# A change to a kernel

A Trainium2 kernel in Tile for eight cores. Each change is traced through the code before it is run; then its result is given, and at the end why.

## The inputs

From the reference program:

~~~python
D_MODEL = 1024
BATCH = 1
SEQ = 256
DEPTH = 2
CHUNK = 64
EPS = 1e-6
F_MIN = 1e-6
DKA = 128
HA = D_MODEL // DKA
WA = HA * DKA
HB = 8
DKB = D_MODEL // HB
DVB = 2 * DKB
WB_QK = HB * DKB
WB_V = HB * DVB
ROPE_BASE = 10000.0
RET_GN_EPS = 1e-5
NC = 64
HC = D_MODEL // NC
WC = HC * NC
W_LORA = 64
A_LORA = 64
RWKV_GN_EPS = 64e-5
C_SHIFT = 3 * WC + 2 * W_LORA + 2 * A_LORA
IN_SIZES = (WA, WA, WA, WA, WA,
            WB_QK, WB_QK, WB_V, WB_V,
            C_SHIFT, WC,
            3 * D_MODEL)
IN_OFFSETS = tuple(int(v) for v in np.cumsum(IN_SIZES)[:-1])
N_IN = int(sum(IN_SIZES))
kernel_name = "hybrid_hgrn2_retention_rwkv7_bidir"
_first_inputs = setup_float32
_narrow_inputs = setup_float32
~~~

The reference program's inputs, by name, type and shape, before any split over the cores:

~~~text
x: bfloat16 [1, 256, 1024]
norm_g: bfloat16 [2, 1024]
w_in: bfloat16 [2, 1024, 18688]
hgrn_lb_logits: bfloat16 [2, 2, 1024]
hgrn_norm_g: bfloat16 [2, 8, 128]
ret_norm_g: bfloat16 [2, 8, 256]
ret_norm_b: bfloat16 [2, 8, 256]
rwkv_mu: bfloat16 [2, 2, 3328]
rwkv_w0: bfloat16 [2, 2, 1024]
rwkv_w_lora_b: bfloat16 [2, 2, 64, 1024]
rwkv_a0: bfloat16 [2, 2, 1024]
rwkv_a_lora_b: bfloat16 [2, 2, 64, 1024]
rwkv_k_k: bfloat16 [2, 1024]
rwkv_k_a: bfloat16 [2, 1024]
rwkv_r_k: bfloat16 [2, 1024]
rwkv_ln_g: bfloat16 [2, 16, 64]
rwkv_ln_b: bfloat16 [2, 16, 64]
w_branch_a: bfloat16 [2, 1024, 1024]
w_branch_b: bfloat16 [2, 2048, 1024]
w_branch_c: bfloat16 [2, 1024, 1024]
w_out: bfloat16 [2, 1024, 1024]
final_norm_g: bfloat16 [1024]
~~~

## The kernel

This version passes the check below. Parts that the changes do not touch are left out, as marked.

~~~python
import numpy as np
from concourse import mybir
import concourse.bass as bass
A = mybir.AluOpType
F = mybir.ActivationFunctionType
BF = mybir.dt.bfloat16
F32 = mybir.dt.float32
U16 = mybir.dt.uint16
D = 1024
T = 256
OFF_A = 0
OFF_B = 5120
OFF_C = 5120 + 6144
OFF_CG = OFF_C + 3328
OFF_M = OFF_CG + 1024
KAP = float(np.exp(-0.5))
GRP = [list(range(8))]
def input_shard_spec():
    return {}
def _bf(x):
    import ml_dtypes
    return np.ascontiguousarray(np.asarray(x, np.float32)).astype(ml_dtypes.bfloat16)
# ... lines 23 to 39 left out
    for li, hs in enumerate((16, 8)):
# ... lines 41 to 58 left out
def kernel(tc, ins, outs):
    nc = tc.nc
    V_, S_, G_, PE_ = nc.vector, nc.scalar, nc.gpsimd, nc.tensor
# ... lines 62 to 65 left out
    with es:
        cp = es.enter_context(tc.sbuf_pool(name="cp", bufs=1))
# ... lines 68 to 73 left out
        def sb(shape, dt=BF, tag=None, pool=None):
            uid[0] += 1
            return (pool or sp).tile(list(shape), dt, name=f"{tag}_{uid[0]}", tag=tag)
        def _ps(pool, nm, shape, dt):
            uid[0] += 1
            return pool.tile(list(shape), dt, name=f"{nm}_{uid[0]}", tag=nm)
        def ps(shape, dt=F32):
            return _ps(pc_, "pc", shape, dt)
        def psa(shape, dt=F32):
            return _ps(pa_, "pa", shape, dt)
        def psj(shape, dt=F32):
            return _ps(pj, "pj", shape, dt)
        NOS = mybir.DependencyInfo(mybir.DependencyClass.NoSync, mybir.DependencyReason.DATA)
        tab = {"load": None, "ops": []}
        def raw(i):
            return getattr(i, "ins", i)
        def act(dst, src, f, **kw):
            i = raw(S_.activation(dst, src, f, **kw))
            if f not in (F.Copy, F.Square, F.Identity):
                if tab["load"] is not None:
                    tc.add_manual_dep(i, tab["load"].name, NOS, reason="table order")
                tab["ops"].append(i)
            return i
        def table(name):
            p = raw(S_.preload_act_table_set(name))
            for o in tab["ops"]:
                tc.add_manual_dep(p, o.name, NOS, reason="table order")
            if tab["load"] is not None and not tab["ops"]:
                tc.add_manual_dep(p, tab["load"].name, NOS, reason="table order")
            tab["load"], tab["ops"] = p, []
# ... lines 104 to 109 left out
        own = ds(pid * 128, 128)
        def weight_tiles():
            return dict(c=sb([128, 8, 640], BF, "wc", wp), a=sb([128, 8, 512], BF, "wa", wp),
                        t=sb([128, 8, 384], BF, "wt", wp), b=sb([128, 8, 512], BF, "wb", wp),
                        m=sb([128, 8, 512], BF, "wm", wp), br=sb([128, 32, 128], BF, "wbr", wp),
                        o=sb([128, 8, 128], BF, "wo", wp))
        def weight_loads(l, w):
            wv = ins["w_in"][l].rearrange("(kk p) n -> p kk n", p=128)
            def ld(dst, off, n=128, mul=128):
                nc.sync.dma_start(out=dst, in_=wv[:, :, ds(pid * mul + off, n)] if mul else wv[:, :, off:off + n])
            ld(w["c"][:, :, 384:640], OFF_C + 3072, 256, 0)
            yield
            ld(w["c"][:, :, 128:256], OFF_C + 1024)
            yield
            ld(w["c"][:, :, 0:128], OFF_C)
            yield
            ld(w["c"][:, :, 256:384], OFF_C + 2048)
            yield
            ld(w["a"][:, :, 128:256], OFF_A + 1024)
            yield
            ld(w["a"][:, :, 256:384], OFF_A + 2048)
            yield
            ld(w["a"][:, :, 0:128], OFF_A)
            yield
            ld(w["t"][:, :, 0:128], OFF_A + 3072)
            yield
            ld(w["t"][:, :, 128:384], OFF_B + 2048, 256, 256)
            yield
            ld(w["b"][:, :, 0:128], OFF_B)
            yield
            ld(w["b"][:, :, 128:256], OFF_B + 1024)
            yield
            ld(w["a"][:, :, 384:512], OFF_A + 4096)
            yield
            ld(w["b"][:, :, 256:512], OFF_B + 4096, 256, 256)
            yield
            ld(w["m"][:, :, 0:128], OFF_CG)
            yield
            for i in range(3):
                ld(w["m"][:, :, 128 + 128 * i:256 + 128 * i], OFF_M + 1024 * i)
                yield
            for j, (nm, nk) in enumerate((("w_branch_a", 8), ("w_branch_b", 16), ("w_branch_c", 8))):
                k0 = (0, 8, 24)[j]
                nc.sync.dma_start(out=w["br"][:, k0:k0 + nk, :], in_=ins[nm][l].rearrange("(kk p) n -> p kk n", p=128)[:, :, own])
                yield
            nc.sync.dma_start(out=w["o"][:], in_=ins["w_out"][l].rearrange("(kk p) n -> p kk n", p=128)[:, :, own])
            yield
        W = [weight_tiles(), None]
        wl0 = weight_loads(0, W[0])
        def const(name, dt, shape, eng=None):
            t = nc.inline_tensor(hc[name], name=f"c_{name}")
            u = sb(shape, dt, f"k_{name}", cp)
            (eng or nc.sync).dma_start(out=u[:], in_=t[:, :])
            return u
        rows = sb([16, 20, 128], BF, "vrows", cp)
        vidx = {}
        nslot = [0]
        def vload(name, src, n, k=1):
            i = nslot[0]
            for j in range(k):
                vidx[name if k == 1 else f"{name}{j}"] = i + j
            nslot[0] += k
            (nc.sync if name in ("ng", "mu") else nc.gpsimd).dma_start(out=rows[0:n, i:i + k, :] if k > 1 else rows[0:n, i, :], in_=src)
        next(wl0)
        ident = const("ident", BF, [128, 128])
# ... lines 175 to 193 left out
        for nm in ("rwkv_k_k", "rwkv_k_a", "rwkv_r_k"):
            vload(nm, ins[nm][:, own], 2)
        bones = const("bones", BF, [128, 128])
        next(wl0)
        cenm = const("cenm", BF, [128, 128])
        cmask = const("cmask", U16, [128, 256])
        cmask4 = cmask[:].rearrange("p (d m t) -> p d m t", d=2, m=2)
        next(wl0)
        next(wl0)
        for nm in ("rwkv_ln_g", "rwkv_ln_b", "hgrn_norm_g"):
            vload(nm, ins[nm].rearrange("l h n -> l (h n)")[:, own], 2)
        next(wl0)
        for nm in ("ret_norm_g", "ret_norm_b"):
            vload(nm, ins[nm].rearrange("l h n -> l (h n)").rearrange("l (c n) -> l c n", n=128)[:, ds(pid * 2, 2), :], 2, 2)
        vload("fg", ins["final_norm_g"].rearrange("(a n) -> a n", a=1)[:, own], 1)
        next(wl0)
        next(wl0)
        amask = const("amask", BF, [128, 128])
# ... lines 212 to 215 left out
        dret = sb([128, 512], BF, "k_dret", cp)
        nc.sync.dma_start(out=dret[:], in_=dtab[ds(pid * 128, 128), :])
        next(wl0)
        x_mine = sb([128, 2, 128], BF, "x_mine", cp)
        nc.sync.dma_start(out=x_mine[:], in_=xr[:, :, own])
        for _ in wl0:
            pass
        ones = sb([128, 128], BF, "ones", cp)
        V_.memset(ones[:], 1.0)
        onesf = sb([128, 256], F32, "onesf", cp)
        V_.memset(onesf[:], 1.0)
# ... lines 227 to 231 left out
        Pt = sb([128, 5, 258], BF, "Pt", cp)
# ... lines 233 to 235 left out
        pfa = sb([128, 2, 258], F32, "pfa", cp)
        G_.memset(pfa[:], 0.0)
        NT0_ = sb([128, 2, 4, 64], BF, "NTZ", cp)
        G_.memset(NT0_[:], 0.0)
        SK = [sb([128, 2, 4, 64], BF, f"SK{k}", cp) for k in range(3)]
        for k in range(3):
            G_.memset(SK[k][:], 0.0)
        smk = sb([128, 6, 2, 32], BF, "smk", cp)
        G_.memset(smk[:], 0.0)
        N0 = sb([128, 2, 4, 64], BF, "NZ", cp)
        G_.memset(N0[:], 0.0)
        Nb = [sb([128, 2, 4, 64], BF, f"Nb{z}", cp) for z in range(2)]
        NPb = [sb([128, 2, 4, 2, 64], BF, f"NPb{z}", cp) for z in range(2)]
        msg = sb([128, 264], BF, "msg", cp)
        V_.memset(msg[:], 0.0)
        def rsqrt(dst, src, scale, eps, tag="rsq_t"):
            t = sb(src.shape, F32, tag)
            act(t[:], src, F.Ln, bias=epst[eps][:], scale=scale)
            act(dst, t[:], F.Exp, scale=-0.5)
        wz = sb([128, 256], BF, "wz", cp)
        V_.memset(wz[:], 0.0)
        def warm(n, rhs):
            t = ps([128, 256])
            for _ in range(n):
                PE_.matmul(t[:], lhsT=wz[:, 0:128], rhs=rhs, start=True, stop=True)
        warm(22, wz[:])
        ss0 = sb([128, 2], F32, "ss0")
        scr = sb([128, 1024], BF, "T3")
        scr2 = sb([128, 1024], BF, "T1")
        act(scr[:], x_tok[:, 0, :], F.Square, accum_out=ss0[:, 0:1])
        V_.scalar_tensor_tensor(scr2[:], x_tok[:, 1, :], 1.0, x_tok[:, 1, :], A.mult, A.mult, accum_out=ss0[:, 1:2])
        rs0 = sb([128, 2], F32, "rs0")
        rsqrt(rs0[:], ss0[:], 1.0 / D, 1e-6)
        table("sigmoid_and_others")
        dgr = sb([128, 2, 128], BF, "dgr")
        for b in range(2):
            V_.tensor_scalar(dgr[:, b, :], ident[:], rs0[:, b:b + 1], None, A.mult)
        vec = sb([128, 20, 16], F32, "vec", cp)
        def vprep(s0, s1, n):
            vps = psa([128, s1 - s0, n], BF)
            for s in range(s0, s1):
                PE_.transpose(vps[:, s - s0, :], rows[0:n, s, :], ident[0:n, 0:n])
            V_.tensor_copy(vec[:, s0:s1, 0:n], vps[:])
        def vc(name, off=0):
            i = vidx[name]
            return vec[:, i, off:off + 1]
        vprep(0, 1, 16)
        hT = sb([128, 8, 256], BF, "hT")
        for kk in range(8):
# ... lines 285 to 288 left out
                V_.tensor_scalar(hT[:, kk, :], tp[:], vc("ng", kk), None, A.mult)
# ... lines 290 to 299 left out
        dg = [sb([128, 5, 3, 128], BF, f"dg{l}", cp) for l in range(2)]
        def make_dg(l, eng):
            for i in (3, 4, 1, 0, 2):
                eng.tensor_scalar(dg[l][:, i, 0, :], ident[:], muc[:, i, l:l + 1], None, A.mult)
                eng.tensor_scalar(dg[l][:, i, 1, :], ident[:], vc(f"mu{i}", 2 * l), None, A.mult)
                eng.tensor_scalar(dg[l][:, i, 2, :], ident[:], vc(f"mu{i}", 2 * l + 1), None, A.mult)
        make_dg(0, V_)
        make_dg(1, G_)
        HP = [slice(0, 64), slice(64, 128)]
        rest = {}
        def late_consts():
            vprep(8, 9, 4)
            vprep(9, 12, 2)
            lbl = vidx["hgrn_lb_logits"]
            lbv = sb([128, 2, 2], F32, "lbv", cp)
            oml = sb([128, 2, 2], F32, "oml", cp)
            noml = sb([128, 2, 2], F32, "noml", cp)
            fml = sb([128, 2, 2], F32, "fml", cp)
            V_.memset(lbv[:], 0.0)
            lbd = sb([128, 2], F32, "lbd", cp)
            V_.tensor_sub(lbd[:], vec[:, lbl, 2:4], vec[:, lbl, 0:2])
            act(lbv[:, 1, :], lbd[:], F.Sigmoid)
            V_.tensor_scalar(oml[:], lbv[:], -1.0, 1.0, A.mult, A.add)
            V_.tensor_scalar(noml[:], lbv[:], 1.0, -1.0, A.mult, A.add)
            V_.tensor_scalar(fml[:], lbv[:], -1.0, 1e-6, A.mult, A.add)
            nka = sb([128, 2], F32, "nka", cp)
            V_.tensor_scalar(nka[:], vec[:, vidx["rwkv_k_a"], 0:2], -1.0, None, A.mult)
            idb = sb([128, 64], BF, "idb", cp)
            for h in range(2):
                V_.tensor_copy(idb[HP[h], :], ident[HP[h], HP[h]])
            swp = sb([128, 128], BF, "swp", cp)
            V_.tensor_copy(swp[:, 0:64], ident[:, 64:128])
            V_.tensor_copy(swp[:, 64:128], ident[:, 0:64])
            rest.update(lbv=lbv, oml=oml, noml=noml, fml=fml, nka=nka, swp=swp, idb=idb)
        def late_vec():
            n2 = nslot[0] - 1
            vprep(12, n2, 2)
            vprep(n2, n2 + 1, 1)
        def late_x():
            xps = psj([128, 256], BF)
            for b in range(2):
                PE_.transpose(xps[:, b * 128:(b + 1) * 128], x_mine[:, b, :], ident[:])
            xo = sb([128, 256], F32, "xown", cp)
            V_.tensor_copy(xo[:], xps[:])
            rest["xown"] = xo
        def gather(dst, src, pat):
            with tc.collective(replica_groups=GRP, shared_outs=[dst], sems=1) as cc:
                (recv,) = cc.sems
                cc.remote_dma_broadcast_einops(dst, src, remote_sem=recv, repeat=pat)
                cc.wait_inc(recv, 16, acquire=[dst])
        def mmh(o, lhsT, rhs, h, start=True, stop=True):
            PE_.matmul(o, lhsT=lhsT, rhs=rhs, start=start, stop=stop, tile_position=(64 * h, 64 * h))
        def layer(l, hT):
            w = W[l]
            R = {}
            gate = [None] * 7
            R["gate"] = gate
            def proj(dst, wt, c0):
                for kk in range(8):
                    PE_.matmul(dst, lhsT=wt[:, kk, c0:c0 + 128], rhs=hT[:, kk, :], start=kk == 0, stop=kk == 7)
            def projg(dst, wt, c0):
                for kk in range(8):
                    PE_.matmul(dst, lhsT=wt[:, kk, c0:c0 + 128], rhs=hT[:, kk, :], start=kk == 0, stop=kk == 7)
                    yield 131
            def shift(dst, i):
                PE_.matmul(dst, lhsT=dg[l][:, i, 0, :], rhs=Pt[:, i, 1:257], start=True, stop=False)
                PE_.matmul(dst, lhsT=dg[l][:, i, 1, :], rhs=Pt[:, i, 0:256], start=False, stop=False)
                PE_.matmul(dst, lhsT=dg[l][:, i, 2, :], rhs=Pt[:, i, 2:258], start=False, stop=True)
            def gate_part(k, sp_, i0):
                n = len(sp_)
                b = psj([128, n, 256])
                for j, (g, c0) in enumerate(sp_):
                    yield from projg(b[:, j, :], w[g], c0)
                gx = sb([128, n, 256], BF, f"gx{k % 2}")
# ... lines 374 to 401 left out
            def upto(g, n):
                for _ in range(n):
                    c_ = next(g, None)
                    if c_ is None:
                        return
                    yield c_
            def background():
# ... lines 409 to 414 left out
                def sig(q):
                    act(sf[:, q], xa[:, q], F.Exp, scale=-1.0)
                    act(sf[:, q], sf[:, q], F.Ln, bias=epst[1.0][:])
                    act(sf[:, q], sf[:, q], F.Exp, scale=-1.0)
# ... lines 419 to 423 left out
                QK = sb([128, 3, 256], BF, "QK")
# ... lines 425 to 434 left out
                X = {}
# ... lines 436 to 480 left out
                SD = psa([128, 6, 2, 32])
                def sd_level(li, s):
                    for d in range(2):
                        for g in range(8):
                            q, b = g % 4, g // 4
                            gs = slice(32 * g, 32 * g + 32)
                            lt, rt = (X[s][:, d, gs], X[s][:, d, gs]) if s else (xk[:, d, gs], xq[:, d, gs])
                            PE_.matmul(SD[32 * q:32 * q + 32, 2 * li + d, b, :], lhsT=lt, rhs=rt, start=True, stop=True, tile_position=(0, 32 * q))
                        yield 220
# ... lines 490 to 526 left out
                GB = sb([128, 2, 256], BF, "GB")
                HB = sb([128, 2, 256], BF, "HB")
# ... lines 529 to 532 left out
                GA = sb([128, 256], BF, "GA")
                V_.tensor_scalar(GA[:], gate[0], vc("hgrn_norm_g", l), None, A.mult)
                ST = psa([128, 2, 256])
# ... lines 536 to 585 left out
            BG = background()
            debt = [0]
            hp = [None]
            def fg(on):
                if on:
                    hp[0] = tc.high_priority(offset=4000)
                    hp[0].__enter__()
                else:
                    hp[0].__exit__(None, None, None)
                    hp[0] = None
            def bg(ns):
                fg(False)
                debt[0] += ns
                while debt[0] > 0:
                    c_ = next(BG, None)
                    if c_ is None:
                        debt[0] = 0
                        break
                    debt[0] -= c_
                fg(True)
            def ck(c):
                return slice(64 * c, 64 * c + 64)
            def chain_c():
                b0 = psj([128, 2, 256])
                proj(b0[:, 0, :], w["c"], 384)
                S_.activation(Pt[:, 3, 1:257], b0[:, 0, :], F.Copy)
                proj(b0[:, 1, :], w["c"], 512)
                V_.tensor_copy(Pt[:, 4, 1:257], b0[:, 1, :])
                s34 = ps([128, 2, 256])
                shift(s34[:, 0, :], 3)
                th = sb([128, 256], BF, "th")
                act(th[:], s34[:, 0, :], F.Tanh)
                b1 = psj([128, 2, 256])
                proj(b1[:, 1, :], w["c"], 128)
                V_.tensor_copy(Pt[:, 1, 1:257], b1[:, 1, :])
                shift(s34[:, 1, :], 4)
                ac = sb([128, 256], BF, "ac")
                V_.tensor_copy(ac[:], s34[:, 1, :])
                LW = ps([128, 2, 256])
                for d in range(2):
                    PE_.matmul(LW[:, d, :], lhsT=wlb[:, l, d, :], rhs=th[:], start=True, stop=True)
                sw = sb([128, 2, 256], F32, "sw")
                ca = sb([128, 2, 256], BF, "ca")
                for d in range(2):
                    act(sw[:, d, :], LW[:, d, :], F.Sigmoid, bias=vc("rwkv_w0", 2 * l + d))
                bm = sb([128, 2, 2], F32, "bm")
                for d in range(2):
                    V_.tensor_tensor_scan(pfc[:, d, 1:257], onesf[:], sw[:, d, :], 0.0, A.mult, A.add)
                V_.tensor_scalar(bm[:, 0, :], pfc[:, :, 128:129].rearrange("p d o -> p (d o)"), KAP, None, A.mult)
                V_.tensor_scalar(bm[:, 1, :], pfc[:, :, 128:129].rearrange("p d o -> p (d o)"), -KAP, None, A.mult)
                s10 = ps([128, 2, 256])
                shift(s10[:, 1, :], 1)
                LA = ps([128, 2, 256])
                for d in range(2):
                    PE_.matmul(LA[:, d, :], lhsT=alb[:, l, d, :], rhs=ac[:], start=True, stop=True)
                for d in range(2):
                    act(ca[:, d, :], LA[:, d, :], F.Sigmoid, bias=na0[:, 2 * l + d:2 * l + d + 1], scale=-1.0)
                if l == 0:
                    late_consts()
                table("natural_log_exp_and_others")
                kkr = sb([128, 256], BF, "kkr")
                V_.tensor_scalar(kkr[:], s10[:, 1, :], vc("rwkv_k_k", l), None, A.mult)
                sqk = sb([128, 256], BF, "sqk")
                S_.activation(sqk[:], s10[:, 1, :], F.Square, scale=vc("rwkv_k_k", l))
                kbf = sb([128, 256], BF, "kbf")
                S_.activation(kbf[:], s10[:, 1, :], F.Copy)
                proj(b1[:, 0, :], w["c"], 0)
                V_.tensor_copy(Pt[:, 0, 1:257], b1[:, 0, :])
                ssk = ps([128, 256])
                PE_.matmul(ssk[:], lhsT=bones[:], rhs=sqk[:], start=True, stop=True)
                inv = sb([128, 256], BF, "invk")
                rsqrt(inv[:], ssk[:], 1.0, 1e-12, "rsqk")
                EE = sb([128, 2, 2, 258], BF, "EE")
                for d, s in ((0, 1), (0, 0), (1, 0), (1, 1)):
                    act(EE[:, d, s, 0:257], pfc[:, d, 0:257], F.Exp, scale=KAP if s else -KAP, bias=bm[:, s, d:d + 1])
                b2 = psj([128, 256])
                proj(b2[:], w["c"], 256)
                V_.tensor_copy(Pt[:, 2, 1:257], b2[:])
                shift(s10[:, 0, :], 0)
                rbf = sb([128, 256], BF, "rbf")
                S_.activation(rbf[:], s10[:, 0, :], F.Copy)
                BKD = sb([128, 2, 2, 256], BF, "BKD")
# ... lines 668 to 673 left out
                XBK = sb([128, 2, 2, 256], BF, "XBK")
                XZR = sb([128, 2, 2, 256], BF, "XZR")
                EK = [EE[:, 0, 1, 1:257], EE[:, 1, 0, 0:256]]
                EZ = [EE[:, 0, 0, 0:256], EE[:, 1, 1, 1:257]]
                ER = [EE[:, 0, 0, 1:257], EE[:, 1, 1, 0:256]]
# ... lines 679 to 700 left out
                vfm = sb([128, 256], BF, "vfm")
# ... lines 702 to 704 left out
                def zr_scores(k):
                    q = ps([128, 2, 4, 64])
                    m, z = ((1, 0), (0, 1), (1, 1))[k]
                    for d in range(2):
                        for c in range(4):
                            for h in range(2):
                                mmh(q[HP[h], d, c, :], XBK[HP[h], d, m, ck(c)], XZR[HP[h], d, z, ck(c)], h)
                    V_.copy_predicated(SK[k][:], cmask4[:, :, z:z + 1, :].to_broadcast([128, 2, 4, 64]), q[:])
                N, NT, NP = N0, NT0_, NPb[1]
                for j in range(6):
# ... lines 715 to 717 left out
                    for d in range(2):
# ... lines 719 to 746 left out
                        else:
                            p2 = ps([128, 4, 64])
                            for c in range(4):
                                for h in range(2):
                                    mmh(p2[HP[h], c, :], N[HP[h], d, c, :], NP[HP[h], d, c, 1, :], h)
                            V_.tensor_tensor(NPn[:, d, :, 1, :], p2[:], NP[:, d, :, 1, :], A.add)
                        if d == 0:
                            if j in (1, 2, 3):
                                zr_scores(j - 1)
                                pass
                        else:
                            if j == 2:
                                vt = ps([128, 4, 64], BF)
                                for c in range(4):
                                    for h in range(2):
                                        PE_.transpose(vt[HP[h], c, :], vfm[HP[h], ck(c)], ident[HP[h], HP[h]], tile_position=(64 * h, 64 * h))
                                vtk = sb([128, 4, 64], BF, "vtk")
                                S_.activation(vtk[:], vt[:], F.Copy)
                            if j == 4:
                                xt_ps = ps([128, 2, 2, 3, 64], BF)
                                for dd in range(2):
                                    for m in range(2):
                                        for s in range(3):
                                            c = s if dd == 0 else 3 - s
                                            for h in range(2):
                                                PE_.transpose(xt_ps[HP[h], dd, m, s, :], XBK[HP[h], dd, m, ck(c)], ident[HP[h], HP[h]], tile_position=(64 * h, 64 * h))
                                XT = sb([128, 2, 2, 3, 64], BF, "XT")
                                for dd in range(2):
                                    S_.activation(XT[:, dd], xt_ps[:, dd], F.Copy)
                            bg(1900)
                    N, NP = Nn, NPn
# ... lines 778 to 785 left out
                KZ, BR, KR = SK
                def cc_(s, d):
                    return s if d == 0 else 3 - s
                U = sb([128, 4, 2, 64], BF, "U")
                Ss = [None] * 3
                oc = [None, None]
                def o_terms(c):
                    sf_, sb_ = c, 3 - c
                    t = [(vtk, (c,), KR[:, 0], None), (vtk, (c,), KR[:, 1], None), (U, (sf_, 0), BR[:, 0], None), (U, (sb_, 1), BR[:, 1], None)]
                    if sf_ > 0:
                        t.append((Ss[sf_ - 1], (0,), None, 0))
                    if sb_ > 0:
                        t.append((Ss[sb_ - 1], (1,), None, 1))
                    if c == 0:
                        t[3], t[-1] = t[-1], t[3]
                    if c == 3:
                        t[2], t[-1] = t[-1], t[2]
                    return t
                def o_mm(c, k0, k1):
                    ts = o_terms(c)
                    for k in range(k0, min(k1, len(ts))):
                        a_, ix, sc_, d = ts[k]
                        for h in range(2):
                            rhs = XZR[HP[h], d, 1, ck(c)] if sc_ is None else sc_[HP[h], c, :]
                            mmh(oc[c // 2][HP[h], (c % 2) * 64:(c % 2) * 64 + 64], a_[(HP[h],) + ix + (slice(0, 64),)], rhs, h, k == 0, k == len(ts) - 1)
                for s in range(4):
# ... lines 812 to 814 left out
                    B = ps([128, 3, 2, 64])
# ... lines 816 to 832 left out
                    if s < 3:
# ... lines 834 to 841 left out
                        else:
                            V_.tensor_tensor(Ss[s][:], B[:, 2], Ss[s - 1][:], A.add)
                        bg(450)
                    else:
                        o_mm(0, 0, 4)
                        o_mm(3, 0, 4)
                        bps = ps([128, 256])
                        PE_.matmul(bps[:], lhsT=bones[:], rhs=qq[:], start=True, stop=True)
                        bon = sb([128, 256], BF, "bon")
                        V_.tensor_tensor(bon[:], bps[:], vfm[:], A.mult)
                        o_mm(0, 4, 9)
                        o_mm(3, 4, 9)
                ob = sb([128, 256], BF, "ob")
                V_.tensor_copy(ob[:, 0:128], oc[0][:])
                S_.activation(ob[:, 128:256], oc[1][:], F.Copy)
                bg(400)
                GC = sb([128, 256], BF, "GC")
                V_.tensor_scalar(GC[:], gate[3], vc("rwkv_ln_g", l), None, A.mult)
                HC = sb([128, 256], BF, "HC")
                V_.scalar_tensor_tensor(HC[:], bon[:], vc("rwkv_ln_b", l), gate[3], A.add, A.mult)
                cps = ps([128, 256])
                PE_.matmul(cps[:], lhsT=cenm[:], rhs=ob[:], start=True, stop=True)
                sq = sb([128, 256], BF, "sqc")
                S_.activation(sq[:], cps[:], F.Square)
                cg = sb([128, 256], BF, "cgc")
                V_.tensor_tensor(cg[:], cps[:], GC[:], A.mult)
                bg(400)
                vps = ps([128, 256])
                PE_.matmul(vps[:], lhsT=bones[:], rhs=sq[:], start=True, stop=True)
                rst = sb([128, 256], BF, "rstc")
                rsqrt(rst[:], vps[:], 1.0 / 64, 64e-5)
                y1 = sb([128, 256], BF, "yc1")
                V_.tensor_tensor(y1[:], cg[:], rst[:], A.mult)
                yc = sb([128, 256], BF, "yc")
                V_.tensor_tensor(yc[:], y1[:], HC[:], A.add)
                return yc
            yg = {"a": sb([128, 8, 256], BF, "T1"), "b": sb([128, 8, 512], BF, "ygb"), "c": sb([128, 8, 256], BF, "T2")}
            with tc.collective(replica_groups=GRP, shared_outs=[yg[k][:] for k in "bac"], sems=3) as cc:
                csem = dict(zip("bac", cc.sems))
                def send(k, src):
                    cc.remote_dma_broadcast_einops(yg[k][:], src, remote_sem=csem[k], repeat="R p f -> S p R f")
                    cc.wait_inc(csem[k], 16, acquire=[yg[k][:]])
                R["send"] = send
                fg(True)
                yc = chain_c()
                send("c", yc[:])
                fg(False)
                for _ in BG:
                    pass
            if l == 0:
                late_x()
                W[1] = weight_tiles()
                rest["wl1"] = weight_loads(1, W[1])
                for _ in range(7):
                    next(rest["wl1"])
            xown = rest["xown"]
            pa = [ps([128, 256]) for _ in range(3)]
            for r in range(16):
                PE_.matmul(pa[1][:], lhsT=w["br"][:, 8 + r, :], rhs=yg["b"][:, r // 2, (r % 2) * 256:(r % 2) * 256 + 256], start=r == 0, stop=r == 15)
# ... lines 901 to 906 left out
            m1 = sb([128, 256], BF, "m1")
            V_.tensor_tensor(m1[:], ma_[:], mb_[:], A.add)
            for r in range(8):
                PE_.matmul(pa[2][:], lhsT=w["br"][:, 24 + r, :], rhs=yg["c"][:, r, :], start=r == 0, stop=r == 7)
            mc = sb([128, 256], BF, "mc")
            V_.tensor_tensor(mc[:], pa[2][:], gate[6], A.mult)
            mx = sb([128, 256], BF, "mx")
            V_.tensor_tensor(mx[:], mc[:], m1[:], A.add)
            warm(14, mx[:])
            mg = sb([128, 8, 256], BF, "T3")
            gather(mg[:], mx[:], "R p f -> S p R f")
            po = ps([128, 256])
            for r in range(8):
                PE_.matmul(po[:], lhsT=w["o"][:, r, :], rhs=mg[:, r, :], start=r == 0, stop=r == 7)
            V_.tensor_tensor(xown[:], po[:], xown[:], A.add)
        def sumsq(dst_hi, dst_lo):
            xown = rest["xown"]
            xs = sb([128, 256], BF, "xsq")
            S_.activation(xs[:], xown[:], F.Square)
            fs = ps([128, 2])
            for b in range(2):
                PE_.matmul(fs[:, b:b + 1], lhsT=xs[:, b * 128:b * 128 + 128], rhs=ones[:, 0:1], start=True, stop=True)
            V_.tensor_copy(dst_hi, fs[:])
            V_.tensor_tensor(dst_lo, fs[:], dst_hi, A.subtract)
        PEONLY = {mybir.EngineType.PE}
        with tc.manual_schedule(engines=PEONLY):
            layer(0, hT)
        xown = rest["xown"]
        V_.tensor_copy(msg[:, 0:256], xown[:])
        sumsq(msg[:, 256:258], msg[:, 258:260])
        warm(26, msg[:, 0:256])
        xg = sb([128, 8, 264], BF, "T3")
        gather(xg[:], msg[:], "R p f -> S p R f")
        fss = sb([128, 2], F32, "fss")
        V_.tensor_reduce(fss[:], xg[:, :, 256:260].rearrange("p r (o b) -> p b r o", b=2), axis=mybir.AxisListType.XY, op=A.add)
        frs = sb([128, 2], F32, "frs")
        rsqrt(frs[:], fss[:], 1.0 / D, 1e-6)
        table("sigmoid_and_others")
        dgr1 = sb([128, 2, 128], BF, "dgr")
        rsp = ps([128, 256])
        for b in range(2):
            V_.tensor_scalar(dgr1[:, b, :], ident[:], frs[:, b:b + 1], None, A.mult)
            PE_.matmul(rsp[:, b * 128:b * 128 + 128], lhsT=ones[:], rhs=dgr1[:, b, :], start=True, stop=True)
        xgg = sb([128, 8, 256], BF, "T1")
        for r in range(8):
            (V_ if r % 2 else G_).tensor_scalar(xgg[:, r, :], xg[:, r, 0:256], vc("ng", 8 + r), None, A.mult)
        warm(14, xg[:, 0, 0:256])
        rsx = sb([128, 256], BF, "rsx")
        V_.tensor_copy(rsx[:], rsp[:])
        hT1 = sb([128, 8, 256], BF, "hT")
        for k, sl in (("t", (slice(0, 1), slice(0, 1), slice(0, 256, 128))), ("b", (slice(0, 1), slice(0, 1), slice(0, 512, 128))),
                      ("m", (slice(0, 1), slice(0, 1), slice(0, 512, 128))), ("a", (slice(0, 1), slice(0, 1), slice(384, 385))),
                      ("o", (slice(0, 1), slice(0, 1), slice(0, 1)))):
            n = len(range(*sl[2].indices(512)))
            G_.tensor_copy(W[1][k][sl], xg[0:1, 0:1, 0:n])
        G_.tensor_copy(W[1]["br"][0:1, 0:32:8, 0:1], xg[0:1, 0:4, 0:1])
        for _ in rest["wl1"]:
            pass
        for r in range(0, 8, 2):
            V_.tensor_tensor(hT1[:, r:r + 2, :], xgg[:, r:r + 2, :], rsx[:].unsqueeze(1).to_broadcast([128, 2, 256]), A.mult)
        with tc.manual_schedule(engines=PEONLY):
            layer(1, hT1)
        fmsg = sb([128, 2, 132], BF, "fmsg")
        V_.memset(fmsg[:], 0.0)
        xf = sb([128, 256], BF, "xf")
        V_.tensor_scalar(xf[:], xown[:], vc("fg"), None, A.mult)
        fp = ps([128, 2, 128], BF)
        for b in range(2):
            PE_.transpose(fp[:, b, :], xf[:, b * 128:b * 128 + 128], ident[:])
        V_.tensor_copy(fmsg[:, :, 0:128], fp[:])
        xs = sb([128, 256], BF, "xsq")
        S_.activation(xs[:], xown[:], F.Square)
        fs = ps([128, 2])
        for b in range(2):
            PE_.matmul(fs[:, b:b + 1], lhsT=xs[:, b * 128:b * 128 + 128], rhs=ones[:, 0:1], start=True, stop=True)
        V_.tensor_copy(fmsg[:, :, 128:129], fs[:].unsqueeze(2))
        V_.tensor_tensor(fmsg[:, :, 129:130], fs[:].unsqueeze(2), fmsg[:, :, 128:129], A.subtract)
        fin = sb([128, 8, 264], BF, "T1")
        gather(fin[:], fmsg[:].rearrange("p b n -> p (b n)"), "R p f -> S p R f")
        fv = fin[:].rearrange("p r (b n) -> p r b n", b=2)
        fss = sb([128, 2], F32, "fss")
        V_.tensor_reduce(fss[:], fv[:, :, :, 128:130].rearrange("p r b o -> p b r o"), axis=mybir.AxisListType.XY, op=A.add)
        frs = sb([128, 2], F32, "frs")
        rsqrt(frs[:], fss[:], 1.0 / D, 1e-6)
        ot = sb([128, 2, 8, 128], BF, "T2")
        for b in range(2):
            V_.tensor_scalar(ot[:, b], fv[:, :, b, 0:128], frs[:, b:b + 1], None, A.mult)
            nc.sync.dma_start(out=out[0, b * 128:b * 128 + 128, :], in_=ot[:, b].rearrange("p r n -> p (r n)"))
~~~

## The check

Each version is built for the chip and then run in the instruction-level simulator with its race detector on. The run must end, and the outputs must be finite and agree with the reference within bounds. A version can fail by a data race, a semaphore race, a deadlock, NaN or inf, wrong values, a read of memory that it has not written, or a refusal by the build. The simulator fills memory that was never written with NaN and refuses most reads of bytes that still belong to an earlier tile. Tile gives a tile its slot at its first write; tiles of one tag take their slots in the order in which the code first writes them, while other ready work may be reordered; a deadlock over slots is found when the kernel is built.

## Change 1, to the kernel above

~~~diff
--- before.py
+++ after.py
@@ -205,7 +205,7 @@
         next(wl0)
         for nm in ("ret_norm_g", "ret_norm_b"):
             vload(nm, ins[nm].rearrange("l h n -> l (h n)").rearrange("l (c n) -> l c n", n=128)[:, ds(pid * 2, 2), :], 2, 2)
-        vload("fg", ins["final_norm_g"].rearrange("(a n) -> a n", a=1)[:, own], 1)
+        vload("ngo", ins["norm_g"][:, own], 2)
         next(wl0)
         next(wl0)
         amask = const("amask", BF, [128, 128])
@@ -216,6 +216,8 @@
         dret = sb([128, 512], BF, "k_dret", cp)
         nc.sync.dma_start(out=dret[:], in_=dtab[ds(pid * 128, 128), :])
         next(wl0)
+        fgb = sb([128, 128], BF, "fgb", cp)
+        nc.gpsimd.dma_start(out=fgb[:], in_=ins["final_norm_g"][own].partition_broadcast(128))
         x_mine = sb([128, 2, 128], BF, "x_mine", cp)
         nc.sync.dma_start(out=x_mine[:], in_=xr[:, :, own])
         for _ in wl0:
@@ -248,6 +250,8 @@
         NPb = [sb([128, 2, 4, 2, 64], BF, f"NPb{z}", cp) for z in range(2)]
         msg = sb([128, 264], BF, "msg", cp)
         V_.memset(msg[:], 0.0)
+        iz = sb([128, 384], BF, "iz", cp)
+        G_.memset(iz[:], 0.0)
         def rsqrt(dst, src, scale, eps, tag="rsq_t"):
             t = sb(src.shape, F32, tag)
             act(t[:], src, F.Ln, bias=epst[eps][:], scale=scale)
@@ -258,7 +262,7 @@
             t = ps([128, 256])
             for _ in range(n):
                 PE_.matmul(t[:], lhsT=wz[:, 0:128], rhs=rhs, start=True, stop=True)
-        warm(22, wz[:])
+        warm(15, wz[:])
         ss0 = sb([128, 2], F32, "ss0")
         scr = sb([128, 1024], BF, "T3")
         scr2 = sb([128, 1024], BF, "T1")
@@ -327,21 +331,13 @@
             idb = sb([128, 64], BF, "idb", cp)
             for h in range(2):
                 V_.tensor_copy(idb[HP[h], :], ident[HP[h], HP[h]])
+            V_.tensor_copy(iz[:, 128:256], ident[:])
             swp = sb([128, 128], BF, "swp", cp)
             V_.tensor_copy(swp[:, 0:64], ident[:, 64:128])
             V_.tensor_copy(swp[:, 64:128], ident[:, 0:64])
             rest.update(lbv=lbv, oml=oml, noml=noml, fml=fml, nka=nka, swp=swp, idb=idb)
         def late_vec():
-            n2 = nslot[0] - 1
-            vprep(12, n2, 2)
-            vprep(n2, n2 + 1, 1)
-        def late_x():
-            xps = psj([128, 256], BF)
-            for b in range(2):
-                PE_.transpose(xps[:, b * 128:(b + 1) * 128], x_mine[:, b, :], ident[:])
-            xo = sb([128, 256], F32, "xown", cp)
-            V_.tensor_copy(xo[:], xps[:])
-            rest["xown"] = xo
+            vprep(12, nslot[0], 2)
         def gather(dst, src, pat):
             with tc.collective(replica_groups=GRP, shared_outs=[dst], sems=1) as cc:
                 (recv,) = cc.sems
@@ -349,14 +345,14 @@
                 cc.wait_inc(recv, 16, acquire=[dst])
         def mmh(o, lhsT, rhs, h, start=True, stop=True):
             PE_.matmul(o, lhsT=lhsT, rhs=rhs, start=start, stop=stop, tile_position=(64 * h, 64 * h))
-        def layer(l, hT):
+        def layer(l, hT, finish, first=None):
             w = W[l]
             R = {}
             gate = [None] * 7
             R["gate"] = gate
-            def proj(dst, wt, c0):
+            def proj(dst, wt, c0, src=None):
                 for kk in range(8):
-                    PE_.matmul(dst, lhsT=wt[:, kk, c0:c0 + 128], rhs=hT[:, kk, :], start=kk == 0, stop=kk == 7)
+                    PE_.matmul(dst, lhsT=wt[:, kk, c0:c0 + 128], rhs=(src or hT)[:, kk, 0:256], start=kk == 0, stop=kk == 7)
             def projg(dst, wt, c0):
                 for kk in range(8):
                     PE_.matmul(dst, lhsT=wt[:, kk, c0:c0 + 128], rhs=hT[:, kk, :], start=kk == 0, stop=kk == 7)
@@ -606,18 +602,32 @@
             def ck(c):
                 return slice(64 * c, 64 * c + 64)
             def chain_c():
+                src = first["xg"] if first else hT
+                def evac(i, p, eng):
+                    if first:
+                        V_.tensor_tensor(Pt[:, i, 1:257], p, first["rsx"][:], A.mult)
+                    elif eng is S_:
+                        S_.activation(Pt[:, i, 1:257], p, F.Copy)
+                    else:
+                        V_.tensor_copy(Pt[:, i, 1:257], p)
                 b0 = psj([128, 2, 256])
-                proj(b0[:, 0, :], w["c"], 384)
-                S_.activation(Pt[:, 3, 1:257], b0[:, 0, :], F.Copy)
-                proj(b0[:, 1, :], w["c"], 512)
-                V_.tensor_copy(Pt[:, 4, 1:257], b0[:, 1, :])
+                proj(b0[:, 0, :], w["c"], 384, src)
+                if first:
+                    proj(b0[:, 1, :], w["c"], 512, src)
+                    first["rs"]()
+                evac(3, b0[:, 0, :], S_)
+                if not first:
+                    proj(b0[:, 1, :], w["c"], 512, src)
+                evac(4, b0[:, 1, :], V_)
                 s34 = ps([128, 2, 256])
                 shift(s34[:, 0, :], 3)
                 th = sb([128, 256], BF, "th")
                 act(th[:], s34[:, 0, :], F.Tanh)
                 b1 = psj([128, 2, 256])
-                proj(b1[:, 1, :], w["c"], 128)
-                V_.tensor_copy(Pt[:, 1, 1:257], b1[:, 1, :])
+                proj(b1[:, 1, :], w["c"], 128, src)
+                evac(1, b1[:, 1, :], V_)
+                if first:
+                    first["hT"]()
                 shift(s34[:, 1, :], 4)
                 ac = sb([128, 256], BF, "ac")
                 V_.tensor_copy(ac[:], s34[:, 1, :])
@@ -633,6 +643,8 @@
                     V_.tensor_tensor_scan(pfc[:, d, 1:257], onesf[:], sw[:, d, :], 0.0, A.mult, A.add)
                 V_.tensor_scalar(bm[:, 0, :], pfc[:, :, 128:129].rearrange("p d o -> p (d o)"), KAP, None, A.mult)
                 V_.tensor_scalar(bm[:, 1, :], pfc[:, :, 128:129].rearrange("p d o -> p (d o)"), -KAP, None, A.mult)
+                if l == 0:
+                    late_consts()
                 s10 = ps([128, 2, 256])
                 shift(s10[:, 1, :], 1)
                 LA = ps([128, 2, 256])
@@ -640,15 +652,13 @@
                     PE_.matmul(LA[:, d, :], lhsT=alb[:, l, d, :], rhs=ac[:], start=True, stop=True)
                 for d in range(2):
                     act(ca[:, d, :], LA[:, d, :], F.Sigmoid, bias=na0[:, 2 * l + d:2 * l + d + 1], scale=-1.0)
-                if l == 0:
-                    late_consts()
-                table("natural_log_exp_and_others")
                 kkr = sb([128, 256], BF, "kkr")
                 V_.tensor_scalar(kkr[:], s10[:, 1, :], vc("rwkv_k_k", l), None, A.mult)
                 sqk = sb([128, 256], BF, "sqk")
                 S_.activation(sqk[:], s10[:, 1, :], F.Square, scale=vc("rwkv_k_k", l))
                 kbf = sb([128, 256], BF, "kbf")
                 S_.activation(kbf[:], s10[:, 1, :], F.Copy)
+                table("natural_log_exp_and_others")
                 proj(b1[:, 0, :], w["c"], 0)
                 V_.tensor_copy(Pt[:, 0, 1:257], b1[:, 0, :])
                 ssk = ps([128, 256])
@@ -756,10 +766,10 @@
                                 pass
                         else:
                             if j == 2:
-                                vt = ps([128, 4, 64], BF)
+                                vt = ps([128, 4, 64])
                                 for c in range(4):
                                     for h in range(2):
-                                        PE_.transpose(vt[HP[h], c, :], vfm[HP[h], ck(c)], ident[HP[h], HP[h]], tile_position=(64 * h, 64 * h))
+                                        mmh(vt[HP[h], c, :], vfm[HP[h], ck(c)], cenm[HP[h], HP[h]], h)
                                 vtk = sb([128, 4, 64], BF, "vtk")
                                 S_.activation(vtk[:], vt[:], F.Copy)
                             if j == 4:
@@ -851,24 +861,22 @@
                         V_.tensor_tensor(bon[:], bps[:], vfm[:], A.mult)
                         o_mm(0, 4, 9)
                         o_mm(3, 4, 9)
-                ob = sb([128, 256], BF, "ob")
-                V_.tensor_copy(ob[:, 0:128], oc[0][:])
-                S_.activation(ob[:, 128:256], oc[1][:], F.Copy)
-                bg(400)
                 GC = sb([128, 256], BF, "GC")
                 V_.tensor_scalar(GC[:], gate[3], vc("rwkv_ln_g", l), None, A.mult)
                 HC = sb([128, 256], BF, "HC")
                 V_.scalar_tensor_tensor(HC[:], bon[:], vc("rwkv_ln_b", l), gate[3], A.add, A.mult)
-                cps = ps([128, 256])
-                PE_.matmul(cps[:], lhsT=cenm[:], rhs=ob[:], start=True, stop=True)
                 sq = sb([128, 256], BF, "sqc")
-                S_.activation(sq[:], cps[:], F.Square)
                 cg = sb([128, 256], BF, "cgc")
-                V_.tensor_tensor(cg[:], cps[:], GC[:], A.mult)
+                vps = ps([128, 256])
+                for i in range(2):
+                    hs = slice(128 * i, 128 * i + 128)
+                    S_.activation(sq[:, hs], oc[i][:], F.Square)
+                    V_.tensor_tensor(cg[:, hs], oc[i][:], GC[:, hs], A.mult)
                 bg(400)
-                vps = ps([128, 256])
-                PE_.matmul(vps[:], lhsT=bones[:], rhs=sq[:], start=True, stop=True)
-                rst = sb([128, 256], BF, "rstc")
+                for i in range(2):
+                    hs = slice(128 * i, 128 * i + 128)
+                    PE_.matmul(vps[:, hs], lhsT=bones[:], rhs=sq[:, hs], start=True, stop=True)
+                rst = sb([128, 256], F32, "rstc")
                 rsqrt(rst[:], vps[:], 1.0 / 64, 64e-5)
                 y1 = sb([128, 256], BF, "yc1")
                 V_.tensor_tensor(y1[:], cg[:], rst[:], A.mult)
@@ -889,12 +897,10 @@
                 for _ in BG:
                     pass
             if l == 0:
-                late_x()
                 W[1] = weight_tiles()
                 rest["wl1"] = weight_loads(1, W[1])
                 for _ in range(7):
                     next(rest["wl1"])
-            xown = rest["xown"]
             pa = [ps([128, 256]) for _ in range(3)]
             for r in range(16):
                 PE_.matmul(pa[1][:], lhsT=w["br"][:, 8 + r, :], rhs=yg["b"][:, r // 2, (r % 2) * 256:(r % 2) * 256 + 256], start=r == 0, stop=r == 15)
@@ -913,47 +919,51 @@
             mx = sb([128, 256], BF, "mx")
             V_.tensor_tensor(mx[:], mc[:], m1[:], A.add)
             warm(14, mx[:])
+            po_mm = finish(w)
             mg = sb([128, 8, 256], BF, "T3")
             gather(mg[:], mx[:], "R p f -> S p R f")
+            return po_mm(mg)
+        PEONLY = {mybir.EngineType.PE}
+        def finish0(w):
             po = ps([128, 256])
-            for r in range(8):
-                PE_.matmul(po[:], lhsT=w["o"][:, r, :], rhs=mg[:, r, :], start=r == 0, stop=r == 7)
-            V_.tensor_tensor(xown[:], po[:], xown[:], A.add)
-        def sumsq(dst_hi, dst_lo):
-            xown = rest["xown"]
-            xs = sb([128, 256], BF, "xsq")
-            S_.activation(xs[:], xown[:], F.Square)
-            fs = ps([128, 2])
-            for b in range(2):
-                PE_.matmul(fs[:, b:b + 1], lhsT=xs[:, b * 128:b * 128 + 128], rhs=ones[:, 0:1], start=True, stop=True)
-            V_.tensor_copy(dst_hi, fs[:])
-            V_.tensor_tensor(dst_lo, fs[:], dst_hi, A.subtract)
-        PEONLY = {mybir.EngineType.PE}
+            PE_.matmul(po[:], lhsT=x_mine[:, 0, :], rhs=iz[:, 128:384], start=True, stop=False)
+            PE_.matmul(po[:], lhsT=x_mine[:, 1, :], rhs=iz[:, 0:256], start=False, stop=False)
+            def mm(mg):
+                for r in range(8):
+                    PE_.matmul(po[:], lhsT=w["o"][:, r, :], rhs=mg[:, r, :], start=False, stop=r == 7)
+                xs = sb([128, 256], BF, "xsq")
+                S_.activation(xs[:], po[:], F.Square)
+                V_.tensor_scalar(msg[:, 0:256], po[:], vc("ngo", 1), None, A.mult)
+                fs = ps([128, 2])
+                for b in range(2):
+                    PE_.matmul(fs[:, b:b + 1], lhsT=xs[:, b * 128:b * 128 + 128], rhs=ones[:, 0:1], start=True, stop=True)
+                V_.tensor_copy(msg[:, 256:260].bitcast(F32), fs[:])
+                warm(26, msg[:, 0:256])
+                return po
+            return mm
         with tc.manual_schedule(engines=PEONLY):
-            layer(0, hT)
-        xown = rest["xown"]
-        V_.tensor_copy(msg[:, 0:256], xown[:])
-        sumsq(msg[:, 256:258], msg[:, 258:260])
-        warm(26, msg[:, 0:256])
+            po0 = layer(0, hT, finish0)
         xg = sb([128, 8, 264], BF, "T3")
         gather(xg[:], msg[:], "R p f -> S p R f")
+        xhi = sb([128, 256], BF, "xhi", cp)
+        xlo = sb([128, 256], BF, "xlo", cp)
+        S_.activation(xhi[:], po0[:], F.Copy)
+        V_.tensor_tensor(xlo[:], po0[:], xhi[:], A.subtract)
         fss = sb([128, 2], F32, "fss")
-        V_.tensor_reduce(fss[:], xg[:, :, 256:260].rearrange("p r (o b) -> p b r o", b=2), axis=mybir.AxisListType.XY, op=A.add)
+        V_.tensor_reduce(fss[:], xg[:, :, 256:260].bitcast(F32).rearrange("p r b -> p b r"), axis=mybir.AxisListType.X, op=A.add)
         frs = sb([128, 2], F32, "frs")
         rsqrt(frs[:], fss[:], 1.0 / D, 1e-6)
         table("sigmoid_and_others")
         dgr1 = sb([128, 2, 128], BF, "dgr")
-        rsp = ps([128, 256])
         for b in range(2):
             V_.tensor_scalar(dgr1[:, b, :], ident[:], frs[:, b:b + 1], None, A.mult)
-            PE_.matmul(rsp[:, b * 128:b * 128 + 128], lhsT=ones[:], rhs=dgr1[:, b, :], start=True, stop=True)
-        xgg = sb([128, 8, 256], BF, "T1")
-        for r in range(8):
-            (V_ if r % 2 else G_).tensor_scalar(xgg[:, r, :], xg[:, r, 0:256], vc("ng", 8 + r), None, A.mult)
-        warm(14, xg[:, 0, 0:256])
         rsx = sb([128, 256], BF, "rsx")
-        V_.tensor_copy(rsx[:], rsp[:])
         hT1 = sb([128, 8, 256], BF, "hT")
+        def rs_mm():
+            rsp = ps([128, 256])
+            for b in range(2):
+                PE_.matmul(rsp[:, b * 128:b * 128 + 128], lhsT=ones[:], rhs=dgr1[:, b, :], start=True, stop=True)
+            V_.tensor_copy(rsx[:], rsp[:])
         for k, sl in (("t", (slice(0, 1), slice(0, 1), slice(0, 256, 128))), ("b", (slice(0, 1), slice(0, 1), slice(0, 512, 128))),
                       ("m", (slice(0, 1), slice(0, 1), slice(0, 512, 128))), ("a", (slice(0, 1), slice(0, 1), slice(384, 385))),
                       ("o", (slice(0, 1), slice(0, 1), slice(0, 1)))):
@@ -962,33 +972,40 @@
         G_.tensor_copy(W[1]["br"][0:1, 0:32:8, 0:1], xg[0:1, 0:4, 0:1])
         for _ in rest["wl1"]:
             pass
-        for r in range(0, 8, 2):
-            V_.tensor_tensor(hT1[:, r:r + 2, :], xgg[:, r:r + 2, :], rsx[:].unsqueeze(1).to_broadcast([128, 2, 256]), A.mult)
+        def make_hT1():
+            for r in range(0, 8, 2):
+                V_.tensor_tensor(hT1[:, r:r + 2, :], xg[:, r:r + 2, 0:256], rsx[:].unsqueeze(1).to_broadcast([128, 2, 256]), A.mult)
+        fmsg = [sb([128, 132], BF, f"fmsg{b}", cp) for b in range(2)]
+        for b in range(2):
+            V_.memset(fmsg[b][:], 0.0)
+        fint = sb([128, 2, 8, 132], BF, "T1")
+        fin = [fint[:, b] for b in range(2)]
+        def finish1(w):
+            po = [ps([128, 128]) for _ in range(2)]
+            for b in range(2):
+                bs = slice(128 * b, 128 * b + 128)
+                PE_.matmul(po[b][:], lhsT=xhi[:, bs], rhs=ident[:], start=True, stop=False)
+                PE_.matmul(po[b][:], lhsT=xlo[:, bs], rhs=ident[:], start=False, stop=False)
+            def mm(mg):
+                for b in range(2):
+                    bs = slice(128 * b, 128 * b + 128)
+                    for r in range(8):
+                        PE_.matmul(po[b][:], lhsT=mg[:, r, bs], rhs=w["o"][:, r, :], start=False, stop=r == 7)
+                    xs = sb([128, 128], BF, f"fsq{b}")
+                    S_.activation(xs[:], po[b][:], F.Square, accum_out=fmsg[b][:, 128:130].bitcast(F32))
+                    V_.tensor_tensor(fmsg[b][:, 0:128], po[b][:], fgb[:], A.mult)
+                with tc.collective(replica_groups=GRP, shared_outs=fin, sems=2) as cc:
+                    for b in range(2):
+                        cc.remote_dma_broadcast_einops(fin[b], fmsg[b][:], remote_sem=cc.sems[b], repeat="R p f -> S p R f")
+                        cc.wait_inc(cc.sems[b], 16, acquire=[fin[b]])
+            return mm
         with tc.manual_schedule(engines=PEONLY):
-            layer(1, hT1)
-        fmsg = sb([128, 2, 132], BF, "fmsg")
-        V_.memset(fmsg[:], 0.0)
-        xf = sb([128, 256], BF, "xf")
-        V_.tensor_scalar(xf[:], xown[:], vc("fg"), None, A.mult)
-        fp = ps([128, 2, 128], BF)
-        for b in range(2):
-            PE_.transpose(fp[:, b, :], xf[:, b * 128:b * 128 + 128], ident[:])
-        V_.tensor_copy(fmsg[:, :, 0:128], fp[:])
-        xs = sb([128, 256], BF, "xsq")
-        S_.activation(xs[:], xown[:], F.Square)
-        fs = ps([128, 2])
-        for b in range(2):
-            PE_.matmul(fs[:, b:b + 1], lhsT=xs[:, b * 128:b * 128 + 128], rhs=ones[:, 0:1], start=True, stop=True)
-        V_.tensor_copy(fmsg[:, :, 128:129], fs[:].unsqueeze(2))
-        V_.tensor_tensor(fmsg[:, :, 129:130], fs[:].unsqueeze(2), fmsg[:, :, 128:129], A.subtract)
-        fin = sb([128, 8, 264], BF, "T1")
-        gather(fin[:], fmsg[:].rearrange("p b n -> p (b n)"), "R p f -> S p R f")
-        fv = fin[:].rearrange("p r (b n) -> p r b n", b=2)
-        fss = sb([128, 2], F32, "fss")
-        V_.tensor_reduce(fss[:], fv[:, :, :, 128:130].rearrange("p r b o -> p b r o"), axis=mybir.AxisListType.XY, op=A.add)
-        frs = sb([128, 2], F32, "frs")
-        rsqrt(frs[:], fss[:], 1.0 / D, 1e-6)
+            layer(1, hT1, finish1, dict(xg=xg, rs=rs_mm, rsx=rsx, hT=make_hT1))
         ot = sb([128, 2, 8, 128], BF, "T2")
         for b in range(2):
-            V_.tensor_scalar(ot[:, b], fv[:, :, b, 0:128], frs[:, b:b + 1], None, A.mult)
+            fss = sb([128, 1], F32, f"ffs{b}")
+            V_.tensor_reduce(fss[:], fin[b][:, :, 128:130].bitcast(F32).rearrange("p r o -> p (r o)"), axis=mybir.AxisListType.X, op=A.add)
+            frs = sb([128, 1], F32, f"ffr{b}")
+            rsqrt(frs[:], fss[:], 1.0 / D, 1e-6, f"ffl{b}")
+            V_.tensor_scalar(ot[:, b], fin[b][:, :, 0:128], frs[:], None, A.mult)
             nc.sync.dma_start(out=out[0, b * 128:b * 128 + 128, :], in_=ot[:, b].rearrange("p r n -> p (r n)"))
~~~

### Trace

1. Hunks in order.
 - `vload("fg"...)` becomes `vload("ngo", ins["norm_g"][:, own], 2)`, in the same slot of `rows`.
 - `fgb` [128,128] is DMA-filled on the gpsimd queue. `iz` [128,384] is memset, and `warm(22)` becomes 15.
 - `late_consts` copies `ident` into `iz[:,128:256]`. `late_vec` becomes one vprep, and `late_x` goes.
 - `layer` takes `finish` and `first`, and `proj` takes `src`.
 - chain_c gains `evac`, `rs` and `hT` calls. `late_consts` moves earlier and `table` later.
 - `vt` becomes an fp32 product with `cenm`. `ob`, `cps` and one `bg(400)` go, and `rst` becomes F32.
 - The residual moves into PSUM (`finish0`, `finish1`) with `xhi`/`xlo`. Sums of squares travel as fp32 in bf16 columns.
 - The last gather splits in two over `fint`, tag T1, with two semaphores.

2. Is `ngo` written before it is read? The load fills `rows[0:2, i, :]`, two layers by 128 own columns. `vprep(12, nslot[0], 2)` transposes `rows[0:2]` against `ident[0:2,0:2]`, and the last slot now has two valid rows where fg had one. `vc("ngo", 1)` is column 1, layer 1's gain, and vprep's `tensor_copy` to `vec[:, s0:s1, 0:2]` writes it. Each transpose output has two bf16 elements, an even run. The call of `late_vec` lies in a left-out part, but the call is not edited. No remaining printed line reads `vc("fg")`.

3. `fgb`: who writes it? One gpsimd DMA of 128 values with step 0 over 128 partitions. The source repeats, and the Trainium skill's DMA page permits a repeated source. `V_.tensor_tensor(fmsg[b][:, 0:128], po[b][:], fgb[:], A.mult)` reads it as token by feature, which is why it is spread over partitions.

4. Layer 0's residual. `iz` columns are 0..127 zero, 128..255 identity, 256..383 zero. The first matmul takes `iz[:,128:384]`, so with start=True it gives po[:,0:128] = x_mine[:,0]^T and po[:,128:256] = 0. The second takes `iz[:,0:256]`, adding zero on the left and x_mine[:,1]^T on the right. The eight `w["o"]` matmuls then use start=False, and r=7 stops. Is the open group's bank cleared by another start=True between? `po` is its own PSUM tile, padded to one bank (256 fp32 = 1 KiB), and live tiles do not share a bank. The PSUM page's rule that first_mm clears a whole bank therefore cannot reach it. `iz` is written by `G_.memset` and then by `V_.tensor_copy` inside `late_consts`, which is traced in chain_c, well before `finish0`.

5. PSUM slots around `po`. In `mm`, `fs` and the warm tile are first written after `po`. `fs` is released by its copy to `msg`. `po` is released by the `xhi` and `xlo` reads, which need only the po matmuls. Nothing that releases `po` waits for a later ps tile, so no slot cycle appears. In layer 1 `po[0]` and `po[1]` follow the three `pa` tiles, all of which are consumed on the way to `mx`.

6. Message format. `msg[:, 256:260].bitcast(F32)` starts at byte 512 and holds two fp32, matching fs [128,2]. In `xg` a row is 264*2 = 528 bytes, so the sums sit at 512+528r: 512, 2624 (r=4), 4208 (r=7), all multiples of 4. The reduce over r gives [128,2]. The low half of an fp32 can look like a bf16 NaN. Does any engine read it as bf16? Projections read `[:, kk, 0:256]`, `make_hT1` reads `0:256`, the warm matmuls read `msg[:,0:256]`, and the G_ copies read `xg[0:1,0:1,0:n]` with n at most 4, or `xg[0:1,0:4,0:1]`. Only the byte-moving broadcast touches it under the bf16 name. Whether the simulator tests copied bytes for NaN is not shown.

7. Layer 1 start. `src` is xg, holding gain times x without rsqrt. Projection sums over features and rs depends only on the token, so multiplying the result by `rsx` is exact algebra. Order: proj 384, proj 512, `first["rs"]()` traces the rsp matmuls and the rsx copy, then `evac(3)` and `evac(4)` read `rsx`. So rsx has a writer first. `evac` has one PSUM and one SBUF input, which VectorE allows. `proj(b1[:,0,:], w["c"], 0)` has no src and reads hT1. `first["hT"]()` ran after `evac(1)` and writes rows 0:2, 2:4, 4:6, 6:8. The first `bg` comes later, so background reads follow too.

8. Table order. The moved `late_consts` holds a Sigmoid, and it still precedes `table("natural_log_exp_and_others")`. `table` adds edges from every op in `tab["ops"]`, so `lbv` and `ca` come before the load. Square and Copy between need no listing. `kkr` reads a vec column that vprep(8..12) fills, now even earlier.

9. Centring moved to `vt`. `mmh` gives out[t,v] = sum_k vfm[k,t]*cenm[k,v] per 64 block. The output terms are vtk, U and Ss products, all apparently linear in v, and the old `cps` applied the same `cenm` to their sum. The value axis is untouched by the score products, so centring commutes. `bon` still uses uncentred `vfm` and enters through HC after the normalisation, as before. vt is fp32, 4*64*4 = 1 KiB, one bank. The two tile positions write partitions 0–63 and 64–127, different quadrants; the PSUM page measures the row-tile collision on one bank × quadrant.

10. `oc[i]` is now read by ScalarE Square and VectorE multiply, a same-bank pair. Tile's bank tracker serialises two engines on one tensor. `vps` has two start=True halves, each complete in one matmul, so clearing bits harms neither.

11. The removed `bg(400)` leaves 4200 + 1000 + 6*1900 + 9*450 = 20650 ns of background traced before `gate[3]` is used, against 21050. Could `gate[3]` still be None? The filling order is in the left-out gate_part and background lines, so this stays open and cannot be counted as a finding.

12. `finish1`. xhi is bf16(po0) and xlo the remainder. `lhsT=xhi[:,bs], rhs=ident` gives token by feature. The `mg[:, r, bs]` matmuls against `w["o"][:, r, :]` give the same orientation. Each b has its own bank. The accumulator output goes to `fmsg[b][:,128:130]` as one fp32 at byte 256. Columns 130:132 were memset.

13. Final gather. `fint` takes 2*8*132*2 = 4224 bytes, the same as the former `fin` [8,264]. Its `tile()` call precedes layer 1's `yg["a"]` of tag T1, but is the first write in that order? yg["a"] is filled in layer 1's collective and `fint` in `mm`, after yg is consumed, so the slot passes in code order. `fin[0]` and `fin[1]` are disjoint halves, each with its own semaphore at 16, so no other increment meets either wait. The core-symmetric send and wait order closes no cycle. The reduce reads `[:, :, 128:130]` as eight fp32, and `frs` scales token rows before the output DMA.

14. Leftover names: `late_x`, `xown` and `sumsq` have no printed caller left. Stationary growth is about 1.5 KiB net, small.

15. No certain fault is found. The riskiest new access is layer 1's projection from unscaled `xg` followed by `evac`; it is closed by `first["rs"]()` standing before `evac(3, ...)`. The remaining risk is step 11's unseen gate order and the fp32 bits in bf16 messages. The forecast is that the version passes.

Verdict before the run: it passes the check (chance of passing: 74 in 100).

### Result

The version produced NaN or inf.

~~~text
concourse.bass_interp.WorkerFailure: Worker process crashed during simulation: 2 (exit code 1), 3 (exit code 1), 4 (exit code 1), 5 (exit code 1), 6 (exit code 1)
Worker 2 raised bass_rust.NonfiniteError: msg_42_230 has 2 nan elements, 0.005918560606060606%
(The other workers' errors are in this exception's `raised`, and on stderr.)
~~~

## Trying a fix

The message counts 2 NaN elements in `msg_42_230`, which is 0.00592% of its 128 × 264 bf16 elements. Step 6 left this open. `V_.tensor_copy(msg[:, 256:260].bitcast(F32), fs[:])` puts fp32 sums into bf16 columns, and the low half of a finite fp32 can carry an all-ones bf16 exponent with a nonzero mantissa. The gather likely tests its source under the tile's own type, so such a half counts as NaN. A repair that keeps the message bf16 has to supply sums whose every bf16 element is a finite number. A rounded value plus its remainder, as in the version before the change, fills the same columns. The same slip stands in `finish1`, where `accum_out` writes `fmsg[b][:, 128:130].bitcast(F32)`. Both writers and both reduces are mended.

~~~diff
--- before.py
+++ after.py
@@ -938,5 +938,6 @@
                 for b in range(2):
                     PE_.matmul(fs[:, b:b + 1], lhsT=xs[:, b * 128:b * 128 + 128], rhs=ones[:, 0:1], start=True, stop=True)
-                V_.tensor_copy(msg[:, 256:260].bitcast(F32), fs[:])
+                V_.tensor_copy(msg[:, 256:258], fs[:])
+                V_.tensor_tensor(msg[:, 258:260], fs[:], msg[:, 256:258], A.subtract)
                 warm(26, msg[:, 0:256])
                 return po
@@ -951,5 +952,5 @@
         V_.tensor_tensor(xlo[:], po0[:], xhi[:], A.subtract)
         fss = sb([128, 2], F32, "fss")
-        V_.tensor_reduce(fss[:], xg[:, :, 256:260].bitcast(F32).rearrange("p r b -> p b r"), axis=mybir.AxisListType.X, op=A.add)
+        V_.tensor_reduce(fss[:], xg[:, :, 256:260].rearrange("p r (o b) -> p b r o", b=2), axis=mybir.AxisListType.XY, op=A.add)
         frs = sb([128, 2], F32, "frs")
         rsqrt(frs[:], fss[:], 1.0 / D, 1e-6)
@@ -993,5 +994,8 @@
                         PE_.matmul(po[b][:], lhsT=mg[:, r, bs], rhs=w["o"][:, r, :], start=False, stop=r == 7)
                     xs = sb([128, 128], BF, f"fsq{b}")
-                    S_.activation(xs[:], po[b][:], F.Square, accum_out=fmsg[b][:, 128:130].bitcast(F32))
+                    fa = sb([128, 1], F32, f"fsa{b}")
+                    S_.activation(xs[:], po[b][:], F.Square, accum_out=fa[:])
+                    V_.tensor_copy(fmsg[b][:, 128:129], fa[:])
+                    V_.tensor_tensor(fmsg[b][:, 129:130], fa[:], fmsg[b][:, 128:129], A.subtract)
                     V_.tensor_tensor(fmsg[b][:, 0:128], po[b][:], fgb[:], A.mult)
                 with tc.collective(replica_groups=GRP, shared_outs=fin, sems=2) as cc:
@@ -1005,5 +1009,5 @@
         for b in range(2):
             fss = sb([128, 1], F32, f"ffs{b}")
-            V_.tensor_reduce(fss[:], fin[b][:, :, 128:130].bitcast(F32).rearrange("p r o -> p (r o)"), axis=mybir.AxisListType.X, op=A.add)
+            V_.tensor_reduce(fss[:], fin[b][:, :, 128:130].rearrange("p r (o b) -> p b r o", b=1), axis=mybir.AxisListType.XY, op=A.add)
             frs = sb([128, 1], F32, f"ffr{b}")
             rsqrt(frs[:], fss[:], 1.0 / D, 1e-6, f"ffl{b}")
~~~

Every message column now holds a finite bf16 number, and each reduce adds eight rounded sums and eight remainders, so the totals keep about 16 bits. The new `fsa0` and `fsa1` tiles take 4 data bytes per partition each before padding. The last reduce uses a view with a unit dimension, which the build could refuse. Layer 1 and the split final gather lie behind the first fault and may hide another. These risks are moderate. Chance of passing: 80 in 100.

The patched version passed the check.

The run confirms the sums as a bf16 part and a bf16 remainder, though the patched version was not run on a chip. The patch only quiets the check: it mends nothing that a chip would meet. It gives up the change's fp32 sums in both messages, and keeps the rest of the change. The `finish1` half was not tested alone: the failing run names only `msg`, so need there is unproven. That the gather tests its source stays a guess.

## Why change 1 failed

The deciding rule is that each operand is judged in the dtype of the view through which it is read. The broadcast reads `msg[:]` with no `bitcast`, so as bf16, whatever bit pattern a `bitcast` stored there. Before the change `V_.tensor_copy(dst_hi, fs[:])` and `V_.tensor_tensor(dst_lo, fs[:], dst_hi, A.subtract)` kept every element a real bf16 value.

On a chip the broadcast moves bytes and the printed reductions read them as F32, so only the checker objects.

The trace in hindsight. Step 6 found the place and left it: "Whether the simulator tests copied bytes for NaN is not shown." It looked only for engines that compute on those bytes as bf16. The check, however, lists NaN or inf as a failure apart from wrong values, and the broadcast's operand is `msg[:]`, all 264 columns. Each core stores 256 sums. If the eight exponent bits of a low half are evenly spread, about 1 in 256 is all ones, so a hit on some core was nearly certain.

Step 12 repeated the omission for `accum_out=fmsg[b][:, 128:130].bitcast(F32)`, checking only its place.

Step 15 named the fp32 bits as a remaining risk but ranked the projection from `xg` as riskier and forecast a pass. The numbers in steps 6 and 13 recount correctly. The gate order left open in step 11 is not shown faulty: the patched version passes without restoring the `bg(400)`.

To carry over. When a change packs fp32 values into a bf16 tile through `bitcast`, check whether any instruction or DMA reads those bytes through a bf16 view, since the simulator can test such a read for NaN in its view's dtype, and count how many low halves could have an all-ones exponent.
